# A change to a kernel

A Trainium2 kernel in raw Bass. Each change is traced through the code before it is run; then its result is given, and at the end why.

## The inputs

From the reference program:

~~~python
D_MODEL = 2048
BATCH = 1
SEQ = 256
DEPTH = 1
DEC_BATCH = 8
DEC_SEQ = 4
PAST_LEN = 2048
PAGE_SIZE = 128
MIX_WIDTH = D_MODEL
GLA_WIDTH = MIX_WIDTH // 2
GLA_HEADS = 4
GLA_DV = GLA_WIDTH // GLA_HEADS
GLA_DK = GLA_DV // 2
GLA_GATE_RANK = 16
GLA_TAU = 16.0
GLA_CHUNK = 16
MOBA_WIDTH = MIX_WIDTH - GLA_WIDTH
MOBA_HEADS = 8
MOBA_DH = MOBA_WIDTH // MOBA_HEADS
MOBA_BLOCK = 256
MOBA_TOPK = 3
MOBA_QBLOCK = 16
PEER_HEADS = 8
PEER_NKEYS = 128
PEER_EXPERTS = PEER_NKEYS * PEER_NKEYS
PEER_TOPK = 16
PEER_QDIM = 128
PEER_TOKEN_BLOCK = 128
PLE_DIM = 256
RMS_EPS = 1e-6
IN_WIDTHS = (GLA_HEADS * GLA_DK, GLA_HEADS * GLA_DK, GLA_WIDTH, GLA_WIDTH, GLA_GATE_RANK,
             MOBA_WIDTH, MOBA_WIDTH, MOBA_WIDTH)
IN_TOTAL = sum(IN_WIDTHS)
kernel_name = 'hymba_gla_moba_peer_decode_step'
_drawn_inputs = setup_inputs
def setup_inputs(seed: int = 0) -> dict:
    key = jax.random.key(seed)
    ks = jax.random.split(key, 24)
    n_pages = PAST_LEN // PAGE_SIZE
    n_used = DEC_BATCH * n_pages
    n_phys = n_used + (n_used + 3) // 4
    D = D_MODEL
    gla_k = GLA_HEADS * GLA_DK
    def nrm(k, shape, s=1.0):
        return s * jax.random.normal(k, shape, jnp.float32)
    return {
        'x_prompt': nrm(ks[0], (BATCH, SEQ, D)),
        'x_sample': nrm(ks[1], (DEC_BATCH, DEC_SEQ, D)),
        'cache_k': nrm(ks[2], (DEPTH, n_phys, PAGE_SIZE, MOBA_HEADS, MOBA_DH)),
        'cache_v': nrm(ks[3], (DEPTH, n_phys, PAGE_SIZE, MOBA_HEADS, MOBA_DH)),
        'state_gla': nrm(ks[4], (DEPTH, DEC_BATCH, GLA_HEADS, GLA_DK, GLA_DV)),
        'page_table': jax.random.permutation(ks[5], n_phys)[:n_used].reshape(DEC_BATCH, n_pages).astype(jnp.int32),
        'p_prompt': nrm(ks[6], (DEPTH, BATCH, SEQ, PLE_DIM)),
        'p_sample': nrm(ks[7], (DEPTH, DEC_BATCH, DEC_SEQ, PLE_DIM)),
        'g_mix': 1.0 + nrm(ks[8], (DEPTH, D), 0.1),
        'w_in': nrm(ks[9], (DEPTH, D, IN_TOTAL), D ** -0.5),
        'w_gate_up': nrm(ks[10], (DEPTH, GLA_GATE_RANK, gla_k), GLA_GATE_RANK ** -0.5),
        'b_gate': nrm(ks[11], (DEPTH, gla_k), 0.1),
        'g_gla_out': 1.0 + nrm(ks[12], (DEPTH, GLA_DV), 0.1),
        'w_out': nrm(ks[13], (DEPTH, MIX_WIDTH, D), MIX_WIDTH ** -0.5),
        'g_ffn': 1.0 + nrm(ks[14], (DEPTH, D), 0.1),
        'w_peer_q': nrm(ks[15], (DEPTH, D, PEER_HEADS * PEER_QDIM), D ** -0.5),
        'peer_sub_keys': nrm(ks[16], (DEPTH, PEER_HEADS, 2, PEER_NKEYS, PEER_QDIM // 2), (PEER_QDIM // 2) ** -0.5),
        'peer_u': nrm(ks[17], (DEPTH, PEER_EXPERTS, D), D ** -0.5),
        'peer_v': nrm(ks[18], (DEPTH, PEER_EXPERTS, D), PEER_HEADS ** -0.5),
        'w_ple_gate': nrm(ks[19], (DEPTH, D, D), D ** -0.5),
        'w_ple_proj': nrm(ks[20], (DEPTH, PLE_DIM, D), PLE_DIM ** -0.5),
        'g_final': 1.0 + nrm(ks[21], (D,), 0.1),
    }
def setup_inputs(seed=0):
    import zlib
    import numpy as np
    out = dict(_drawn_inputs(seed))
    spreads = {}
    factors = {}
    for name, (base, spread) in spreads.items():
        noise = np.random.default_rng([zlib.crc32(name.encode()), seed]).standard_normal(out[name].shape)
        drawn = base * np.exp(spread * noise) if base else spread * noise
        out[name] = __import__('jax').numpy.asarray(drawn.astype(out[name].dtype))
    for name, factor in factors.items():
        out[name] = (out[name] * factor).astype(out[name].dtype)
    return out
~~~

## The kernel

This version passes the check below. Parts that the changes do not touch are left out, as marked.

~~~python
from contextlib import ExitStack
import numpy as np
import concourse.bass as bass
from concourse import mybir
F32 = mybir.dt.float32
I32 = mybir.dt.int32
U32 = mybir.dt.uint32
ALU = mybir.AluOpType
ACT = mybir.ActivationFunctionType
AX = mybir.AxisListType
P = 128
D = 2048
KT = D // P
T = 256
DB, TQ = 8, 4
TS = DB * TQ
N = T + TS
PAST, PAGE = 2048, 128
NPG = PAST // PAGE
NBLK = PAST // 256
GH, GDK, GDV = 4, 128, 256
MH, DH = 8, 128
RANK = 16
PH, PK, PKEYS = 8, 16, 128
NEXP = PKEYS * PKEYS
HK = PH * PK
PLE = 256
EPS = 1e-6
NEG = -1e30
LOW = -3e38
SCALE = float(DH) ** -0.5
QG, KG, RG, VG, VM, QM, KM = 0, 4, 8, 16, 24, 32, 40
OT = VG
NIN = 48
NMO = 24
GT3 = (NIN - NMO) // DB
NOUT, NPQ, NPLE = 16, 8, 16
SLOTS = 4
WT = KT * P
WS = WT + KT * RANK
UNITS = 8
NU = 2 * P + TS
LAG = 20
UR, VR = 7, 5
EVEN = 2 * P - LAG
ROWS_AFTER = (0, 0, 0, 0, 0, 0, 0, 0, 3, 3, 3, 3, 3, 3, 3, 3)
GATE_ORDER = (3, 7, 11, 15, 14, 0, 1, 2, 4, 5, 6, 8, 9, 10, 12, 13)
TRANSIENT = 5
EMB_AT = (176, 184, 192, 200, 208, 244, 248, 252, 254)
LEVELS = (1, 2, 3, 4, 5, 6, 7)
NCONST = 12
class Link:
    def __init__(self, eng, sem):
        self.eng, self.sem, self.n, self.turn, self.per = eng, sem, 0, None, 0
    def count(self):
        return self.n if self.turn is None else self.turn * self.per + self.n
    def __call__(self, ins):
        self.n += 1
        ins.then_inc(self.sem, 1)
        self.eng.wait_ge(self.sem, self.count())
    def enter(self, turn, per):
        self.turn, self.per, self.first = turn, per, self.n
    def leave(self, turns):
        assert self.n - self.first == self.per, (self.n - self.first, self.per)
        self.n = self.first + turns * self.per
        self.turn = None
def program(nc, A, O):
    ctx = ExitStack()
    with ctx:
        def sb(name, shape, dt=F32):
            return ctx.enter_context(nc.sbuf_tensor(name, shape, dt))
        def sem(name):
            return ctx.enter_context(nc.semaphore(name))
        xT = sb("xT", [P, KT, N])
        aT = sb("aT", [P, KT, N])
        wring = sb("wring", [P, SLOTS, WS])
        big = sb("big", [P, 28160])
        ident = sb("ident", [P, P])
        ones = sb("ones", [P, P])
        masks = sb("masks", [P, len(LEVELS), P])
        subk = sb("subk", [P, PH, PKEYS])
        states = sb("states", [P, 3, GH * GDV])
        rstd = sb("rstd", [P, N])
        gmix = sb("gmix", [P, KT])
        gffn = sb("gffn", [P, KT])
        gfin = sb("gfin", [P, KT])
        ggla = sb("ggla", [P, 2])
        bgate = sb("bgate", [P, GH])
        pages = sb("pages", [1, DB * NPG], I32)
        small = sb("small", [P, 64])
        ebend = sb("ebend", [P, GH, DB])
        qe = sb("qe", [P, GH, TS])
        tokb = sb("tokb", [TS, DB])
        fold = sb("fold", [P, TS])
        proj = big[:, 0:NIN * N].rearrange("p (j n) -> p j n", n=N)
        vnat = big[:, NIN * N:NIN * N + 3 * D].rearrange("p (t c) -> p t c", c=D)
        kring = big[:, NIN * N + 3 * D:NIN * N + 3 * D + 8 * 1024].rearrange("p (g h k) -> p g h k", g=8, h=MH)
        vring = ([wring[:, SLOTS - 1, j * 1024:(j + 1) * 1024] for j in range(2)] + [states[:, j, :] for j in (1, 2)] +
                 [vnat[:, t, 0:1024] for t in range(3)] + [subk[:, :, :].rearrange("p h k -> p (h k)")])
        flatx = xT[:, :, :].rearrange("p k n -> p (k n)")
        flata = aT[:, :, :].rearrange("p k n -> p (k n)")
        chunk = [r[:, i * GH * N:(i + 1) * GH * N].rearrange("p (h n) -> p h n", n=N)
                 for r in (flatx, flata) for i in range(4)]
        cumb, dist_e, eq, ek, qs, ks = chunk[0:6]
        osq = flatx[:, 0:8 * N].rearrange("p (j n) -> p j n", n=N)
        st = states[:, :, :].rearrange("p s c -> p (s c)")
        gatt, gatt_s, gatt_top = st[:, 0:1024], st[0:TS, 1024:1152], st[:, 1152:1664]
        gtmp, gtmp_s = st[:, 1664:2688], st[0:TS, 2688:2816]
        gsp = st[:, 1024:2048]
        pdist = flata[:, 2304:2688]
        pbias = [flata[:, 2688 + i * 384:3072 + i * 384] for i in range(2)]
        pprob = [flata[:, 3456 + i * 384:3840 + i * 384] for i in range(2)]
        kflat = big[:, NIN * N + 3 * D:NIN * N + 3 * D + 8 * 1024]
        gstate = [kflat[:, i * 1024:(i + 1) * 1024] for i in range(2)]
        vb = [kflat[0:TS, (2 + i) * 1024:(3 + i) * 1024] for i in range(2)]
        kend = kflat[:, 4096:4096 + 3 * 512].rearrange("p (t c) -> p t c", c=512)
        kendT = kflat[:, 5632:5632 + GH * N].rearrange("p (h n) -> p h n", n=N)
        pprobT = [kflat[:, 6784 + i * 384:7168 + i * 384] for i in range(2)]
        late = flatx[:, GH * N:]
        sbias, sprob, sprobT, so = (late[:, a:b] for a, b in ((0, 512), (512, 1024), (1024, 1536), (1536, 2560)))
        sown = late[0:TS, 2560:2560 + DB * TS].rearrange("p (b k) -> p b k", k=TS)
        sownp, sownT = late[0:TS, 2816:2848], late[0:TS, 2848:2880]
        rows = late[:, 2880:3072]
        rowpair = [rows[:, i * TS:(i + 1) * TS] for i in range(2)]
        rowof = [rows[:, (2 + i) * TS:(3 + i) * TS] for i in range(4)]
        torows = late[0:TS, 3072:3072 + 3 * P]
        alike = st[:, 720:720 + P]
        qpad = st[:, 0:MH * 36]
        s8 = st[0:TS, 512:704]
        psum8 = st[:, 704:712]
        cnat = big[:, 0:3 * D].rearrange("p (t c) -> p t c", c=D)
        slot = [big[:, 2 * D + PH * N + k * D:2 * D + PH * N + (k + 1) * D] for k in range(8)]
        o = 10 * D + PH * N
        prod = big[:, o:o + D]
        o += D
        weight = big[:, o:o + 3 * P]
        o += 3 * P
        hid = big[:, o:o + 3 * P]
        o += 3 * P
        eidx = big[:, o:o + 3 * P].bitcast(U32)
        o += 3 * P
        coef = big[:, o:o + 3 * P]
        o += 3 * P
        ghid = big[:, o:o + 3 * P]
        o += 3 * P
        assert o <= 28160
        qpT = big[:, 2 * D:2 * D + PH * N].rearrange("p (h n) -> p h n", n=N)
        wflat = wring[:, :, :].rearrange("p s w -> p (s w)")
        scores01 = wflat[:, 2 * WS:2 * WS + 32 * P].rearrange("p (t a s k) -> p a t s k", t=2, s=2, k=P)
        scores2 = st[:, 0:16 * P].rearrange("p (s a k) -> p s a k", s=2, k=P)
        diag = wflat[:, 2 * WS + 32 * P:2 * WS + 36 * P].rearrange("p (s c) -> p s c", c=P)
        uring = slot[0:7]
        vring2 = [slot[7]] + [wflat[:, k * D:(k + 1) * D] for k in range(2)] + [flata[:, k * D:(k + 1) * D] for k in range(2)]
        topv = st[:, 2560:2560 + 3 * P]
        negm, rsum = st[:, 2048:2048 + 3 * PH], st[:, 2048 + 3 * PH:2048 + 6 * PH]
        r0 = o
        two = big[:, r0:r0 + 2 * P].rearrange("p (s k) -> p s k", k=P)
        r0 += 2 * P
        half = big[:, r0:r0 + 32].rearrange("p (s k) -> p s k", k=16)
        r0 += 32
        halfi = big[:, r0:r0 + 32].bitcast(U32).rearrange("p (s k) -> p s k", k=16)
        r0 += 32
        halff = big[:, r0:r0 + 32].rearrange("p (s k) -> p s k", k=16)
        r0 += 32
        cand = big[:, r0:r0 + 256]
        r0 += 256
# ... lines 167 to 207 left out
        ps = ctx.enter_context(nc.psum_tensor("ps", [P, 8, 512], F32))
        epsc = small[:, 20:21]
        def sems(text):
            return [sem(n) for n in text.split()]
# ... lines 212 to 255 left out
        HS_OUT, HST_MM, HST_OUT, GATES_MM, GATES_OUT, HS_NEW, HS_SQ, SS_MM, SS_OUT, YS_READY = range(1, 11)
        block = ctx.enter_context(nc.Block())
        TT = [(0, P), (P, P), (T, TS)]
        NG = NPG // 4
        W_OUT, W_PQ = NMO // SLOTS, (NMO + NOUT) // SLOTS
        n_pages = A["kT"].shape[0]
        tile_of = lambda j: min(j // P, 2)
        turns = NU // UNITS
        heads = 2 * PH
        tops = [0, 1]
        for i in range(1, heads):
            tops += [i + 1] * (i + 1 < heads) + [heads + i - 1] * (i <= PH)
        exps = []
        for i in range(heads):
            exps += [i] + [heads + i - 2] * (2 <= i <= PH + 1)
        def then_plain(eng):
            eng.sem_inc(waits_over, 1)
        @block.sync
        def _(sp):
# ... lines 275 to 281 left out
            def weights(turn, width, src, first):
                for k in range(SLOTS):
                    sp.wait_ge(w_slots_free, (turn + first) * SLOTS + k + 1)
                    sp.dma_start(wring[:, k, 0:width], src[bass.ds(turn * SLOTS + k, 1), :, :]
                                 .rearrange("a p w -> p (a w)")).then_inc(w_in[k], 16)
            def k_pages(b, *groups):
                for g in groups:
                    sp.wait_ge(k_free, b * NG + g + 1)
                    for pg in range(4):
                        page = sp.value_load(pages[0:1, bass.ds(b * NPG + g * 4 + pg, 1)], min_val=0, max_val=n_pages - 1)
                        sp.dma_start(kring[:, (g % 2) * 4 + pg, :, :].rearrange("p h k -> p (h k)"),
                                     A["kT"][bass.ds(page, 1), :, :].rearrange("a p c -> p (a c)")).then_inc(k_in[g % 2], 16)
            def v_pages(b, *pairs):
                for g in pairs:
                    sp.wait_ge(v_free, b * 2 * NG + g + 1)
                    for pg in range(2):
                        page = sp.value_load(pages[0:1, bass.ds(b * NPG + g * 2 + pg, 1)], min_val=0, max_val=n_pages - 1)
                        sp.dma_start(vring[(g % 4) * 2 + pg],
                                     A["v"][bass.ds(page, 1), :, :].rearrange("a p c -> p (a c)")).then_inc(v_in[g % 4], 16)
            def gla_weights(b, j):
                sp.wait_ge(gproj_free, b * GT3 + j + 1)
                sp.dma_start(wring[:, j, 0:WT], A["w_in"][bass.ds(b * GT3 + j, 1), :, :]
                             .rearrange("a p w -> p (a w)")).then_inc(gproj_in[j], 16)
# ... lines 305 to 368 left out
            sp.dma_start(pleT, A["pleT"]).then_inc(ple_in, 16)
            sp.wait_ge(top_done, tops.index(heads + PH - 1) + 1)
            for k in range(2):
                sp.dma_start(pnat[k], A["w_pp"][:, k, :]).then_inc(ple_in, 16)
            sp.dma_start(gfins, A["g_fins"]).then_inc(ple_in, 16)
            sp.dma_start(alike2, A["alike"]).then_inc(ple_in, 16)
            for p in range(NPLE):
                if p == 0:
                    sp.wait_ge(emb_mm, len(EMB_AT))
# ... lines 378 to 398 left out
            def state_load(b, par):
                pool.dma_start(gstate[par], A["s0"][bass.ds(b, 1), :, :].rearrange("a p c -> p (a c)")).then_inc(state_in[par], 16)
            def state_store(b, par):
                pool.wait_ge(state_new, b + 1)
                then_plain(pool)
                pool.dma_start(O["s_new"][bass.ds(b, 1), :, :].rearrange("a p c -> p (a c)"), gstate[par]).then_inc(state_out, 16)
                pool.wait_ge(state_out, (b + 1) * 16)
                then_plain(pool)
# ... lines 407 to 426 left out
            def gather_v(j):
                before = j - VR
                if before >= 0:
                    pool.wait_ge(pe_units, before + 1)
                then_plain(pool)
                pool.indirect_dma_start(vring2[j % VR], None, A["vt"],
                                        bass.IndirectOffsetOnAxis(ap=eidx[:, j:j + 1], axis=0)).then_inc(vt_in[j % VR], 16)
# ... lines 434 to 451 left out
        def _(act):
# ... lines 453 to 455 left out
            def root(n):
                act.wait_ge(sum_sq, n)
                act.activation(rstd[:, :], ps[:, 7, 0:N], ACT.Sqrt, bias=epsc, scale=1.0 / D).then_inc(roots, 1)
            def copy_out(i, first, dst):
                for k in range(SLOTS):
                    act.wait_ge(w_slots_free, (i + first) * SLOTS + k + 1 + SLOTS)
                    act.activation(dst[:, bass.ds(i * SLOTS + k, 1), :].rearrange("p a n -> p (a n)"), ps[:, k, 0:N],
                                   ACT.Copy).then_inc(banks_free, 1)
            def values_out(q0):
                for t, (lo, n) in enumerate(TT):
                    for q in range(2):
                        m = 6 * (q0 == 0) + 2 * t + q
                        act.wait_ge(vt_done, m + 1)
                        act.activation(vnat[0:n, t, (q0 + q) * 512:(q0 + q + 1) * 512], ps[0:n, m % 4, :], ACT.Copy).then_inc(vt_out, 1)
# ... lines 470 to 488 left out
            def gla_out(b, j):
                act.wait_ge(gproj_free, b * GT3 + j + 1 + GT3)
                act.activation(proj[:, bass.ds(b * GT3 + j, 1), :].rearrange("p a n -> p (a n)"), ps[:, 3, 0:N], ACT.Copy).then_inc(gbank_free, 1)
# ... lines 492 to 511 left out
            def decays(m):
                n = N if m < 2 else T
                act.wait_ge(exps_in, m + 1)
                act.activation(eq[:, :, 0:n], dist_e[:, :, 0:n], ACT.Relu, scale=-1.0)
                own(act.activation(ek[:, :, 0:n], dist_e[:, :, 0:n], ACT.Relu))
                act.activation(eq[:, :, 0:n], eq[:, :, 0:n], ACT.Exp, scale=-1.0)
                act.activation(ek[:, :, 0:n], ek[:, :, 0:n], ACT.Exp, scale=-1.0).then_inc(exps_out, 1)
            def prompt_exps(h):
                s = h % 2
                if h >= 2:
                    act.wait_ge(pq_s, h - 1)
                act.activation(pbias[s], pdist, ACT.Copy, scale=2.0 ** (-8.0 * (h + 1) / MH)).then_inc(pb_done, 1)
                act.wait_ge(pq_s, h + 1)
                for q, (lo, n) in enumerate(((0, P), (P, 2 * P))):
                    act.activation(pprob[s][:, lo:lo + n], pprob[s][:, lo:lo + n], ACT.Exp, bias=small[:, 4 * s + q:4 * s + q + 1],
                                   accum_out=small[:, 8 + 4 * s + q:9 + 4 * s + q]).then_inc(pe_done, 1)
            def prompt_copies(h):
                act.wait_ge(pt_mm, h + 1)
                act.activation(pprobT[h % 2], ps[:, 7, 0:384], ACT.Copy).then_inc(pt_out, 1)
                act.wait_ge(po_mm, h + 1)
                act.activation(proj[:, OT + 8 + h, 0:T], ps[:, 7, 0:T], ACT.Copy).then_inc(po_out, 1)
            act.wait_ge(late_in, 16)
            for m in range(len(LEVELS) + 1):
                decays(m)
                if m == 0:
                    for t, (lo, n) in enumerate(TT):
                        act.wait_ge(kend_t, t + 1)
                        act.activation(kend[0:n, t, :], ps[0:n, 4 + t, :], ACT.Copy).then_inc(kend_out, 1)
                prompt_exps(m)
                if m:
                    prompt_copies(m - 1)
            prompt_copies(MH - 1)
            for h in range(GH):
                act.wait_ge(og_out, 2 * h + 2)
                act.activation(osq[:, 2 * h:2 * h + 2, :], proj[:, OT + 2 * h:OT + 2 * h + 2, :], ACT.Square).then_inc(og_sq, 1)
            for h in range(GH):
                act.wait_ge(og_ssum, h + 1)
                act.activation(ek[:, h, :], ps[:, 6 + h % 2, 0:N], ACT.Sqrt, bias=epsc, scale=1.0 / GDV).then_inc(og_rt, 1)
            root(2)
            act.wait_ge(gs_mm, 1)
            own(act.activation(gsp[:, 0:512], ps[:, 4, :], ACT.Copy))
            act.activation(gsp[:, 512:1024], ps[:, 5, :], ACT.Copy).then_inc(gs_out, 1)
            def query_copied(h):
                act.wait_ge(query_mm, h + 1)
                act.activation(qpT[:, h, :], ps[:, h % 2, 0:N], ACT.Copy).then_inc(query_out, 1)
            def scores_copied(h):
                act.wait_ge(score_mm, h + 1)
                for hf in range(2):
                    act.activation(scores01[:, h, :, hf, :], ps[:, 2 + 2 * (h % 2) + hf, 0:2 * P].rearrange("p (t k) -> p t k", k=P),
                                   ACT.Copy).then_inc(score_out, 1)
            def turned(t):
                for q in range(4):
                    act.wait_ge(cn_mm, 4 * t + q + 1)
                    act.activation(cnat[:, t, q * 512:(q + 1) * 512], ps[:, 4 + q, :], ACT.Copy).then_inc(cn_out, 1)
            def exponentials(head):
                c = slice(head * PK, (head + 1) * PK)
                act.wait_ge(top_done, tops.index(head) + 1)
                act.activation(weight[:, c], topv[:, c], ACT.Exp, bias=negm[:, head:head + 1],
                               accum_out=rsum[:, head:head + 1]).then_inc(exp_done, 1)
            def gelu(turn_):
                c = slice(turn_ * UNITS, (turn_ + 1) * UNITS)
                act.wait_ge(u_read, (turn_ + 1) * UNITS)
                act.activation(ghid[:, c], hid[:, c], ACT.Gelu).then_inc(gelu_done, 1)
            query_copied(0)
            scores_copied(0)
            turned(0)
            for h in range(1, NPQ):
                query_copied(h)
                if h >= 2:
                    scores_copied(h - 1)
                if h == 3:
                    exponentials(0)
                if h == 6:
                    gelu(0)
            scores_copied(NPQ - 1)
            turned(1)
            act.wait_ge(states_gone, 1)
            act.wait_ge(kv_stored, 16 * 5)
            for q in range(4):
                act.wait_ge(score_mm, PH + q + 1)
                act.activation(scores2[:, q // 2, 4 * (q % 2):4 * (q % 2) + 4].rearrange("p a k -> p (a k)"), ps[:, q, :], ACT.Copy).then_inc(score_out, 1)
            turned(2)
            def embedding_out(m):
                act.wait_ge(emb_mm, m + 1)
                if m < 4:
                    act.activation(cnat[:, 0, m * 512:(m + 1) * 512], ps[:, 1 + m % 3, :], ACT.Copy).then_inc(emb_out, 1)
                elif m == 4:
                    act.activation(embs, ps[:, 1 + m % 3, :], ACT.Copy).then_inc(emb_out, 1)
                else:
                    act.wait_ge(u_read, 2 * P)
                    act.activation(cnat[:, 1, (m - 5) * 512:(m - 4) * 512], ps[:, 1 + m % 3, :], ACT.Copy).then_inc(emb_out, 1)
            def diagonals(a, b):
                for j in range(a, b):
                    act.wait_ge(coef_done, j // UNITS + 1)
                    if j >= 4:
                        act.wait_ge(pe_units, j - 3)
                    token, n = (ident, P) if j < 2 * P else (fold, TS)
                    act.activation(diag[:, j % 4, 0:n], token[:, :], ACT.Copy, scale=coef[:, j:j + 1]).then_inc(diag_set, 1)
                    if j - 2 in EMB_AT[:-1]:
                        embedding_out(EMB_AT.index(j - 2))
            def natural_out(t):
                act.wait_ge(pe_units, (t + 1) * P)
                for c in range(4):
                    act.activation(ynat[t][:, c * 512:(c + 1) * 512], ps[:, 4 * t + c, :], ACT.Copy).then_inc(yn_out, 1)
            def square(j):
                act.wait_ge(el_done, j + 1)
                if j >= 2:
                    act.wait_ge(sq_summed, j - 1)
                act.activation(pairs(sqr[j % 2]), emb[:, GATE_ORDER[j], :, :], ACT.Square).then_inc(sqr_done, 1)
            for turn_ in range(2 * heads):
                if turn_ >= 2:
                    diagonals((turn_ - 2) * UNITS, (turn_ - 1) * UNITS)
                    if turn_ - 2 == P // UNITS:
                        natural_out(0)
                if turn_ % 2 == 0 and turn_ > 0:
                    exponentials(turn_ // 2)
                if turn_ % 2 and 2 <= turn_ // 2 <= PH + 1:
                    exponentials(heads + turn_ // 2 - 2)
                if turn_:
                    gelu(turn_)
            diagonals(2 * P - 2 * UNITS, 2 * P)
            embedding_out(len(EMB_AT) - 1)
            natural_out(1)
            gelu(2 * heads)
            done = 2 * P
            for j in range(NPLE):
                diagonals(done, done + ROWS_AFTER[j])
                done += ROWS_AFTER[j]
                act.wait_ge(tile_mm, j + 1)
                if j >= 2:
                    act.wait_ge(gate_done, j - 1)
                act.activation(gate[j % 2], ps[:, 4 + j % 4, 0:T], ACT.Sigmoid).then_inc(sig_done, 1)
                if j:
                    square(j - 1)
                if j in (0, 3, 6):
                    gelu(2 * heads + 1 + j // 3)
            square(NPLE - 1)
            act.wait_ge(ssq_mm, 1)
            act.activation(rstd[:, 0:T], ps[:, 3, 0:T], ACT.Sqrt, bias=epsc, scale=1.0 / D).then_inc(roots, 1)
            diagonals(done, NU)
            act.wait_ge(pe_units, NU)
            act.wait_ge(u_read, NU)
            act.activation(hs, ps[:, 0, :], ACT.Copy).then_inc(sample_step, 1)
            act.wait_ge(sample_step, HST_MM)
            act.activation(hsT, ps[:, 1, :], ACT.Copy).then_inc(sample_step, 1)
            act.wait_ge(sample_step, GATES_MM)
            act.activation(gates, ps[:, 2, :], ACT.Sigmoid).then_inc(sample_step, 1)
            act.wait_ge(sample_step, HS_NEW)
            act.activation(junk, hs, ACT.Square, accum_out=ssum).then_inc(sample_step, 1)
            act.wait_ge(sample_step, SS_MM)
            act.activation(ssum, ps[:, 1, 0:1], ACT.Sqrt, bias=epsc, scale=1.0 / D).then_inc(sample_step, 1)
        @block.tensor
        def _(pe):
            for s_, n in ((w_slots_free, SLOTS), (banks_free, SLOTS), (k_free, 2), (v_free, 4), (sot_out, 1),
                          (gproj_free, GT3), (gbank_free, 1)):
                pe.sem_inc(s_, n)
            def sum_squares(n):
                pe.wait_ge(sq_added, n)
                pe.matmul(ps[:, 7, 0:N], ones[:, :], rstd[:, :], start=True, stop=True).then_inc(sum_sq, 1)
            def tiles(i, first, rhs, normed_first=None):
                for k in range(SLOTS):
                    pe.wait_ge(w_in[k], (i + first + 1) * 16)
                    pe.wait_ge(banks_free, (i + first) * SLOTS + k + 1)
                    for kt in range(KT):
                        if k == 0 and normed_first is not None:
                            pe.wait_ge(normed, normed_first + kt + 1)
                        mm = pe.matmul(ps[:, k, 0:N], wring[:, k, kt * P:(kt + 1) * P], rhs[:, kt, :],
                                       start=(kt == 0), stop=(kt == KT - 1))
                    mm.then_inc(w_slots_free, 1)
            pe.wait_ge(ones_set, 1)
            sum_squares(1)
            pe.wait_ge(const_in, 16 * NCONST)
            for kt in range(KT):
                pe.wait_ge(normed, kt + 1)
                mm = pe.matmul(ps[0:RANK, 6, 0:N], wz[:, kt, :], aT[:, kt, :], start=(kt == 0), stop=(kt == KT - 1))
            mm.then_inc(z_done, 1)
            pe.wait_ge(z_out, 1)
            for h in range(GH):
                mm = pe.matmul(ps[:, 4 + h, 0:N], wgu[:, h * P:(h + 1) * P], zT, start=True, stop=True)
            mm.then_inc(gate_mm, 1)
            with pe.Fori(0, NMO // SLOTS) as i:
                tiles(i, 0, aT)
            def turn_values(q0):
                for t, (lo, n) in enumerate(TT):
                    for q in range(2):
                        m = 6 * (q0 == 0) + 2 * t + q
                        if m >= 4:
                            pe.wait_ge(vt_out, m - 3)
                        for f in range(4):
                            mm = pe.transpose(ps[0:n, m % 4, f * P:(f + 1) * P], proj[:, VG + 4 * (q0 + q) + f, lo:lo + n], ident[:, :])
                        mm.then_inc(vt_done, 1)
            pe.wait_ge(banks_free, SLOTS + NMO)
            turn_values(2)
            pe.wait_ge(vt_out, 6)
            def pages_scores(b, g):
                if g == 0:
                    pe.wait_ge(qp_done, b + 1)
                pe.wait_ge(k_in[g % 2], (b * 2 + g // 2 + 1) * 64)
                for h in range(MH):
                    for j in range(4):
                        mm = pe.matmul(ps[j * TS:(j + 1) * TS, 0, g * PAGE:(g + 1) * PAGE], qpad[:, h * TS:(h + 1) * TS],
                                       kring[:, (g % 2) * 4 + j, h, :], start=(h == 0), stop=(h == MH - 1), tile_position=(0, j * TS))
                mm.then_inc(k_free, 1)
                if g == NG - 1:
                    for h in range(MH):
                        mm = pe.matmul(ps[0:TS, 1, 0:TS], qpad[:, h * TS:(h + 1) * TS], proj[:, KM + h, T:N], start=(h == 0), stop=(h == MH - 1))
                    mm.then_inc(qk_done, 1)
            def block_sums(b):
                pe.wait_ge(psum_in, b + 1)
                for a in range(2):
                    mm = pe.matmul(ps[0:TS, 2, a:NBLK:2], rowpair[a], psum8[:, 0:NG], start=True, stop=True)
                mm.then_inc(bsum_mm, 1)
            def masks_back(b):
                pe.wait_ge(sel_in, b + 1)
                for a in range(2):
                    mm = pe.matmul(ps[:, 2, 0:NG], torows[:, a * P:(a + 1) * P], s8[:, 40 + a:48:2], start=(a == 0), stop=(a == 1))
                mm.then_inc(sel_mm, 1)
            def row_maxima(b):
                pe.wait_ge(max_in, b + 1)
                for j in range(4):
                    mm = pe.matmul(ps[0:TS, 2, j:j + 1], rowof[j], psum8[:, 4:5], start=True, stop=True)
                mm.then_inc(max_mm, 1)
            def maximum_back(b):
                pe.wait_ge(top_in, b + 1)
                pe.matmul(ps[:, 2, 0:1], torows[:, 2 * P:3 * P], s8[:, 48:49], start=True, stop=True).then_inc(top_mm, 1)
            def turn(b):
                pe.wait_ge(sx_done, 2 * b + 2)
                then_plain(pe)
                for g in range(NG):
                    pe.transpose(ps[:, 4, g * P:(g + 1) * P], sprob[:, g * PAGE:(g + 1) * PAGE], ident[:, :])
                pe.transpose(ps[0:TS, 5, 0:TS], sownp, ident[0:TS, 0:TS]).then_inc(pT_mm, 1)
                pe.matmul(ps[:, 2, 0:1], alike, small[:, 17:18], start=True, stop=False)
                pe.matmul(ps[:, 2, 0:1], torows[:, 2 * P:3 * P], small[0:TS, 19:20], start=False, stop=True).then_inc(den_mm, 1)
            def gla_tile(b, j, second):
                if not second:
                    pe.wait_ge(gproj_in[j], (b + 1) * 16)
                    pe.wait_ge(gbank_free, b * GT3 + j + 1)
                for kt in range(KT // 2 * second, KT // 2 * (1 + second)):
                    mm = pe.matmul(ps[:, 3, 0:N], wring[:, j, kt * P:(kt + 1) * P], aT[:, kt, :],
                                   start=(kt == 0), stop=(kt == KT - 1))
                if second:
                    mm.then_inc(gproj_free, 1)
            def values(b, early):
                pe.wait_ge(pT_out, 2 * b + 2)
                for g in range(2 * NG):
                    if g == NG:
                        early(b)
                    if g == NG + 2:
                        gla_tile(b, 2, 1)
                    pe.wait_ge(v_in[g % 4], (b * 2 + g // 4 + 1) * 32)
                    for c in range(2):
                        for pg in range(2):
                            j = 2 * (g % 2) + pg
                            mm = pe.matmul(ps[j * TS:(j + 1) * TS, 6 + c, :], sprobT[:, (g // 2) * P + j * TS:(g // 2) * P + (j + 1) * TS],
                                           vring[2 * (g % 4) + pg][:, c * 512:(c + 1) * 512], start=(g < 2), stop=(g >= 2 * NG - 2 and j > 0),
                                           tile_position=(0, j * TS))
# ... lines 768 to 771 left out
            def own_heads(b):
                pe.wait_ge(so_out, 2 * b + 2)
                pe.wait_ge(sot_out, b + 1)
                for h in range(MH):
                    mm = pe.matmul(ps[:, 1, TS + h * TQ:TS + (h + 1) * TQ], so[:, h * DH:(h + 1) * DH], fold[:, h * TQ:(h + 1) * TQ], start=True, stop=True)
                mm.then_inc(sot_mm, 1)
            def request(b, heads=True, following=2):
                gla_tile(b, 0, 0)
                if following > 0:
# ... lines 781 to 789 left out
                maximum_back(b)
                if heads:
                    own_heads(b - 1)
                gla_tile(b, 1, 1)
                turn(b)
                gla_tile(b, 2, 0)
                def early(b):
                    if following > 1:
                        pages_scores(b + 2, 0)
                    if following > 0:
                        block_sums(b + 1)
# ... lines 801 to 804 left out
            block_sums(0)
            request(0, heads=False)
            with pe.Fori(1, DB - 2) as b:
                request(b)
# ... lines 809 to 841 left out
            def prompt_scores(h):
                if h:
                    pe.wait_ge(pq_s, h)
                pe.matmul(ps[:, 6, 0:P], proj[:, QM + h, 0:P], proj[:, KM + h, 0:P], start=True, stop=True)
                pe.matmul(ps[:, 6, P:3 * P], proj[:, QM + h, P:T], proj[:, KM + h, 0:T], start=True, stop=True).then_inc(pq_mm, 1)
# ... lines 847 to 894 left out
            def out_half(k, half):
                for kt in range(8 * half, 8 * half + 8):
                    if not half:
                        pe.wait_ge(og_done, kt + 1)
                    mm = pe.matmul(ps[:, k, 0:N], wring[:, k, kt * P:(kt + 1) * P], proj[:, OT + kt, :], start=(kt == 8), stop=(kt == 7))
                if not half:
                    mm.then_inc(w_slots_free, 1)
# ... lines 902 to 915 left out
            def query_tile(h):
                pe.wait_ge(w_in[h % 2], (NMO + NOUT) // SLOTS * 16 + (h // 2 + 1) * 16)
                if h >= 2:
                    pe.wait_ge(query_out, h - 1)
                for kt in range(KT):
                    if h == 0:
                        pe.wait_ge(normed, KT + kt + 1)
                    mm = pe.matmul(ps[:, h % 2, 0:N], wring[:, h % 2, kt * P:(kt + 1) * P], aT[:, kt, :], start=(kt == 0), stop=(kt == KT - 1))
                mm.then_inc(query_mm, 1)
# ... lines 925 to 995 left out
            def back(t):
                pe.wait_ge(yn_out, 4 * t + 4)
                for kt in range(KT):
                    mm = pe.transpose(ps[:, 4 * t + kt // 4, (kt % 4) * P:(kt % 4 + 1) * P], ynat[t][:, kt * P:(kt + 1) * P], ident[:, :])
                mm.then_inc(yt_mm, 1)
# ... lines 1001 to 1009 left out
            def sample_residual():
                pe.wait_ge(yt_out, 1)
                for f in range(4):
                    for c in range(4):
                        pe.matmul(ps[c * TS:(c + 1) * TS, 0, f * P:(f + 1) * P], xT[:, 4 * c + f, T:N], ident[:, :],
                                  start=(f == 0), stop=False, tile_position=(0, c * TS), skip_group_check=True)
            def sample_rows(a, b):
                for j in range(a, b):
                    pe.wait_ge(diag_set, j + 1)
                    pe.wait_ge(vt_in[j % VR], (j // VR + 1) * 16)
                    for c in range(4):
                        mm = pe.matmul(ps[c * TS:(c + 1) * TS, 0, :], diag[:, j % 4, 0:TS], vring2[j % VR][:, c * 512:(c + 1) * 512],
                                       start=False, stop=(j == NU - 1), tile_position=(0, c * TS), skip_group_check=True)
                    mm.then_inc(pe_units, 1)
            def gate_tile(j):
                pe.wait_ge(*wple_in[j])
                if j >= 4:
                    pe.wait_ge(sig_done, j - 3)
                for kt in range(KT):
                    mm = pe.matmul(ps[:, 4 + j % 4, 0:T], homes[j][:, kt * P:(kt + 1) * P], xT[:, kt, 0:T], start=(kt == 0), stop=(kt == KT - 1))
                mm.then_inc(tile_mm, 1)
# ... lines 1031 to 1041 left out
            done = 2 * P
            for j in range(NPLE):
                gate_tile(j)
                sample_rows(done, done + ROWS_AFTER[j])
                done += ROWS_AFTER[j]
            pe.wait_ge(sq_summed, NPLE)
            pe.matmul(ps[:, 3, 0:T], ones[:, :], sqa, start=True, stop=True).then_inc(ssq_mm, 1)
            sample_rows(done, NU)
# ... lines 1050 to 1067 left out
        def _(dve):
            own = Link(dve, dve_own)
            dve.memset(epsc, EPS).then_inc(eps_set, 1)
            def normalise(n, src, dst, gain, then):
                dve.wait_ge(roots, n)
                own(dve.reciprocal(rstd[:, :], rstd[:, :]))
                for kt in range(KT):
                    dve.scalar_tensor_tensor(out=dst[:, kt, :], in0=src[:, kt, :], scalar=gain[:, kt:kt + 1],
                                             in1=rstd[:, :], op0=ALU.mult, op1=ALU.mult).then_inc(then, 1)
            def add_square(x_):
                own(dve.tensor_tensor(sqt, x_, x_, ALU.mult))
                own(dve.tensor_tensor(rstd[:, :], rstd[:, :], sqt, ALU.add))
# ... lines 1080 to 1109 left out
            def queries(b):
                dve.tensor_copy(qpad.rearrange("p (h x) -> p h x", x=TS + TQ)[:, :, 0:TQ],
                                proj[:, QM:QM + MH, bass.ds(T + b * TQ, TQ)]).then_inc(qp_done, 1)
# ... lines 1113 to 1145 left out
            def heads_out(b):
                dve.wait_ge(sot_mm, b + 1)
                dve.tensor_copy(proj[:, OT + 8:OT + 16, bass.ds(T + b * TQ, TQ)],
                                ps[:, 1, TS:2 * TS].rearrange("p (h t) -> p h t", t=TQ)).then_inc(sot_out, 1)
# ... lines 1150 to 1168 left out
            def distances(m):
                B = 2 << m
                n = N if m < 2 else T
                blocks = lambda a: a.rearrange("p (c x) -> p c x", x=B)
                for h in range(GH):
                    src = blocks(cumb[:, h, 0:n])
                    ins = dve.tensor_tensor(blocks(dist_e[:, h, 0:n]), src, src[:, :, B // 2 - 1:B // 2].broadcast_to([P, n // B, B]), ALU.subtract)
                ins.then_inc(exps_in, 1)
            def decayed(m):
                n = N if m < 2 else T
                dve.wait_ge(exps_out, m + 1)
                dve.tensor_tensor(qs[:, :, 0:n], proj[:, QG:QG + 4, 0:n], eq[:, :, 0:n], ALU.mult)
                dve.tensor_tensor(ks[:, :, 0:n], proj[:, KG:KG + 4, 0:n], ek[:, :, 0:n], ALU.mult).then_inc(lev_in, 1)
                dve.wait_ge(lev_in, m + 2)
# ... lines 1183 to 1201 left out
            def own_values(b):
                dve.tensor_scalar(vb[b % 2], vnat[0:TS, 2, 0:1024], tokb[:, b:b + 1], None, ALU.mult).then_inc(vb_done, 1)
            def request_state(b):
                dve.wait_ge(state_mm, b + 1)
                dve.tensor_copy(proj[:, OT:OT + 8, T + b * TQ:T + (b + 1) * TQ], ps[:, 3, 0:8 * TQ].rearrange("p (j t) -> p j t", t=TQ))
                for h in range(GH):
                    s_ = gstate[b % 2][:, h * GDV:(h + 1) * GDV]
                    ins = dve.scalar_tensor_tensor(out=s_, in0=s_, scalar=ebend[:, h, b:b + 1],
                                                   in1=ps[:, 4 + h // 2, (h % 2) * GDV:(h % 2 + 1) * GDV], op0=ALU.mult, op1=ALU.add)
                ins.then_inc(state_new, 1)
# ... lines 1212 to 1220 left out
            def prompt_probabilities(h):
                s = h % 2
                dve.wait_ge(pe_done, 2 * h + 2)
                own(dve.reciprocal(small[:, 8 + 4 * s:10 + 4 * s], small[:, 8 + 4 * s:10 + 4 * s]))
                dve.tensor_scalar(pprob[s][:, 0:P], pprob[s][:, 0:P], small[:, 8 + 4 * s:9 + 4 * s], None, ALU.mult)
                dve.tensor_scalar(pprob[s][:, P:3 * P], pprob[s][:, P:3 * P], small[:, 9 + 4 * s:10 + 4 * s], None, ALU.mult).then_inc(pp_done, 1)
# ... lines 1227 to 1294 left out
            def top_lists(head):
                scores = scores01[:, head % PH, head // PH] if head < heads else scores2[:, :, head - heads]
                own(dve.tensor_copy(two, scores))
                then_plain(dve)
                top16([two[:, s] for s in range(2)], [half[:, s] for s in range(2)], [halfi[:, s] for s in range(2)])
                own(dve.tensor_copy(halff, halfi))
            def top_pairs(head):
                column = head * PK
                own(dve.tensor_tensor(cand.rearrange("p (i j) -> p i j", j=16),
                                      half[:, 0, :].rearrange("p (i o) -> p i o", o=1).broadcast_to([P, 16, 16]),
                                      half[:, 1, :].rearrange("p (o j) -> p o j", o=1).broadcast_to([P, 16, 16]), ALU.add))
                then_plain(dve)
                top16([cand], [top1], [pos1])
                dve.tensor_scalar(posi[:, 0], pos1, 4, None, ALU.logical_shift_right)
                dve.tensor_copy(topv[:, column:column + PK], top1)
                dve.tensor_scalar(negm[:, head:head + 1], top1[:, 0:1], -1.0, None, ALU.mult)
                own(dve.tensor_scalar(posi[:, 1], pos1, 15, None, ALU.bitwise_and))
                own(dve.tensor_copy(posf, posi))
                for s in range(2):
                    ins = dve.tensor_tensor(onehot[:, s], iota16.rearrange("p (o i) -> p o i", o=1).broadcast_to([P, 16, 16]),
                                            posf[:, s].rearrange("p (k o) -> p k o", o=1).broadcast_to([P, 16, 16]), ALU.is_equal)
                own(ins)
                for s in range(2):
                    ins = dve.tensor_tensor(onehot[:, s], onehot[:, s], halff[:, s].rearrange("p (o i) -> p o i", o=1).broadcast_to([P, 16, 16]), ALU.mult)
                own(ins)
                own(dve.tensor_reduce(exf[:, 0:2], onehot, AX.X, ALU.add))
                own(dve.scalar_tensor_tensor(out=exf[:, 2], in0=exf[:, 0], scalar=float(PKEYS), in1=exf[:, 1], op0=ALU.mult, op1=ALU.add))
                dve.tensor_copy(eidx[:, column:column + PK], exf[:, 2]).then_inc(top_done, 1)
            def weights_of(head):
                c = slice(head * PK, (head + 1) * PK)
                dve.wait_ge(exp_done, exps.index(head) + 1)
                own(dve.reciprocal(rsum[:, head:head + 1], rsum[:, head:head + 1]))
                own(dve.tensor_scalar(weight[:, c], weight[:, c], rsum[:, head:head + 1], None, ALU.mult))
            def coefficients(turn_):
                c = slice(turn_ * UNITS, (turn_ + 1) * UNITS)
                dve.wait_ge(gelu_done, turn_ + 1)
                dve.tensor_tensor(coef[:, c], weight[:, c], ghid[:, c], ALU.mult).then_inc(coef_done, 1)
            def dots(a, b):
                for j in range(a, b):
                    dve.wait_ge(u_in[j % UR], (j // UR + 1) * 16)
                    if j:
                        dve.wait_ge(u_read, j)
                    dve.tensor_tensor_reduce(prod, uring[j % UR], cnat[:, tile_of(j), :], 1.0, 0.0, ALU.mult, ALU.add,
                                             hid[:, j:j + 1]).then_inc(u_read, 1)
            def quarters(x):
                for g in range(1, 4):
                    part = slice(TS * g, TS * g + TS)
                    ins = dve.tensor_copy(x[part, 2 * P:2 * P + TS], x[part, 2 * P + TS * g:2 * P + TS * g + TS])
                return ins
            def add_back(t):
                lo, n = TT[t]
                dve.wait_ge(yt_mm, t + 1)
                for q in range(4):
                    x_ = xT[:, 4 * q:4 * q + 4, lo:lo + n]
                    ins = dve.tensor_tensor(x_, x_, ps[:, 4 * (t % 2) + q, :].rearrange("p (k n) -> p k n", n=P)[:, :, 0:n], ALU.add)
                ins.then_inc(yt_out, 1)
            dve.wait_ge(score_out, 2)
            top_lists(0)
            top_pairs(0)
            dve.wait_ge(cn_out, 4)
            for i in range(heads):
                j0 = i * PK
                more, rest = i + 1 < heads, 1 <= i <= PH
                if i + 1 < PH:
                    dve.wait_ge(score_out, 2 * i + 4)
                dots(j0, j0 + 2)
                if more:
                    top_lists(i + 1)
                dots(j0 + 2, j0 + 6)
                if more:
                    top_pairs(i + 1)
                if i:
                    coefficients(2 * i - 1)
                weights_of(i)
                dots(j0 + 6, j0 + 10)
                if rest:
                    dve.wait_ge(score_out, 2 * PH + 4)
                    top_lists(heads + i - 1)
                coefficients(2 * i)
                dots(j0 + 10, j0 + 14)
                if rest:
                    top_pairs(heads + i - 1)
                if 2 <= i <= PH + 1:
                    weights_of(heads + i - 2)
                if i == PH + 1:
                    dve.wait_ge(top_done, len(tops) - (heads - 2 - i))
                    quarters(eidx).then_inc(late_idx, 1)
                    own(quarters(weight))
                    add_back(0)
                dots(j0 + 14, j0 + 16)
            def gated(j):
                e_ = emb[:, GATE_ORDER[j], :, :]
                if j == 0:
                    dve.wait_ge(emb_out, len(EMB_AT))
                dve.wait_ge(sig_done, j + 1)
                dve.tensor_tensor(e_, e_, pairs(gate[j % 2]), ALU.mult).then_inc(gate_done, 1)
                dve.wait_ge(gate_done, j + 1)
                dve.tensor_tensor(e_, e_, pairs(xT[:, GATE_ORDER[j], 0:T]), ALU.add).then_inc(el_done, 1)
                if j:
                    square_added(j - 1)
            def square_added(j):
                dve.wait_ge(sqr_done, j + 1)
                if j == 0:
                    dve.tensor_copy(sqa, sqr[0]).then_inc(sq_summed, 1)
                else:
                    dve.wait_ge(sq_summed, j)
                    dve.tensor_tensor(sqa, sqa, sqr[j % 2], ALU.add).then_inc(sq_summed, 1)
            coefficients(2 * heads - 1)
            dots(2 * P, 2 * P + 8)
            add_back(1)
            coefficients(2 * heads)
            dots(2 * P + 8, 2 * P + 16)
            gated(0)
            coefficients(2 * heads + 1)
            dots(2 * P + 16, 2 * P + 19)
            gated(1)
            dots(2 * P + 19, 2 * P + 22)
            gated(2)
            dots(2 * P + 22, 2 * P + 24)
            gated(3)
            coefficients(2 * heads + 2)
            dots(2 * P + 24, 2 * P + 27)
            gated(4)
            dots(2 * P + 27, 2 * P + 30)
            gated(5)
            dots(2 * P + 30, NU)
            gated(6)
            coefficients(2 * heads + 3)
            for j in range(7, NPLE):
                gated(j)
            square_added(NPLE - 1)
            dve.wait_ge(roots, 3)
            own(dve.reciprocal(rstd[:, 0:T], rstd[:, 0:T]))
            for j in range(NPLE):
                dve.scalar_tensor_tensor(out=emb[:, j, :, :], in0=emb[:, j, :, :], scalar=gfin[:, j:j + 1], in1=pairs(rstd[:, 0:T]),
                                         op0=ALU.mult, op1=ALU.mult).then_inc(y_ready, 1)
            dve.wait_ge(sample_step, HST_MM)
            dve.wait_ge(sample_step, GATES_OUT)
            own(dve.tensor_tensor(gates, gates, embs, ALU.mult))
            dve.tensor_tensor(hs, hs, gates, ALU.add).then_inc(sample_step, 1)
            dve.wait_ge(sample_step, SS_OUT)
            own(dve.reciprocal(ssum, ssum))
            dve.scalar_tensor_tensor(out=hs, in0=hs, scalar=ssum, in1=gfins, op0=ALU.mult, op1=ALU.mult).then_inc(sample_step, 1)
def _weight_tiles(w):
    r, c = w.shape
    return w.reshape(r // P, P, c // P, P).transpose(2, 1, 0, 3).reshape(c // P, P, -1)
def _features(x):
    return x.T.reshape(-1, P, x.shape[0]).transpose(1, 0, 2)
def _constants():
    s, t = np.arange(P)[:, None], np.arange(P)[None, :]
    masks = [((s >> m) == (t >> m)) & ((s >> (m - 1)) % 2 == 0) & ((t >> (m - 1)) % 2 == 1) for m in LEVELS]
    q, k = np.arange(P)[:, None], np.arange(T)[None, :]
    dist = [np.where(q + P * i >= k, k - q - P * i, NEG) for i in range(2)]
    slope = 2.0 ** (-8.0 * np.arange(1, MH + 1) / MH)
    row_slope, row_q = np.repeat(slope, TQ)[:, None], np.tile(np.arange(TQ), MH)[:, None]
    past = (row_slope * (np.arange(PAST)[None, :] - PAST - row_q)).reshape(TS, NPG // 4, 4, PAGE).transpose(2, 0, 1, 3).reshape(P, -1)
    row = np.arange(P)[:, None]
    of_query = row % TS == np.arange(TS)
    pair = [of_query & (row // 64 == a) for a in range(2)]
    page = [of_query & (row // TS == j) for j in range(4)]
    tok = np.arange(TS)
    own = [np.where((tok // TQ == b) & (tok % TQ <= row_q), row_slope * (tok % TQ - row_q), NEG) for b in range(DB)]
    f = lambda a: np.ascontiguousarray(a, dtype=np.float32)
    return {
        "ident": f(np.eye(P)),
        "masks": f(np.stack(masks, 1)),
        "pdist": f(np.concatenate([dist[0][:, 0:P], dist[1]], 1)),
        "sbias": f(past),
        "sown": f(np.stack(own, 1)),
        "rows": f(np.concatenate(pair + page, 1)),
        "torows": f(np.concatenate([pair[0].T, pair[1].T, of_query.T], 1)),
        "alike": f(row % TS == row.T % TS),
        "tokb": f(tok[:, None] // TQ == np.arange(DB)),
        "fold": f(np.arange(P)[:, None] % TS == tok),
    }
def kernel(**inputs):
    import concourse.bacc as bacc
    from concourse.bass_utils import run_bass_kernel_spmd
    x = {k: np.asarray(v) for k, v in inputs.items()}
    w_in = x["w_in"][0]
    c = np.cumsum([0, 512, 512, 1024, 1024, RANK, 1024, 1024, 1024])
    col = lambda i: w_in[:, c[i]:c[i + 1]]
    gain = lambda g: g.reshape(-1, P).T
    tokens = np.concatenate([x["x_prompt"].reshape(T, D), x["x_sample"].reshape(TS, D)])
    ple = np.concatenate([x["p_prompt"].reshape(T, PLE), x["p_sample"].reshape(TS, PLE)])
    arrays = {
        "xT": _features(tokens),
        "pleT": _features(ple),
        "w_in": _weight_tiles(np.concatenate([col(0), col(1), col(3), col(2), col(7), col(5), col(6)], 1)),
        "w_z": col(4).reshape(KT, P, RANK).transpose(1, 0, 2),
        "w_gu": x["w_gate_up"][0],
        "b_gate": gain(x["b_gate"][0]),
        "g_mix": gain(x["g_mix"][0]),
        "g_ffn": gain(x["g_ffn"][0]),
        "g_fin": gain(x["g_final"]),
        "g_gla": gain(x["g_gla_out"][0]),
        "w_out": _weight_tiles(x["w_out"][0]),
        "w_pq": _weight_tiles(x["w_peer_q"][0]),
        "w_ple": _weight_tiles(x["w_ple_gate"][0]),
        "w_plen": x["w_ple_gate"][0].reshape(KT, P, D),
        "g_fins": np.repeat(x["g_final"].reshape(4, 1, 512), TS, axis=1).reshape(P, 512),
        "w_pp": x["w_ple_proj"][0].reshape(PLE // P, P, D).transpose(1, 0, 2),
        "subk": x["peer_sub_keys"][0].transpose(1, 3, 0, 2).reshape(P, PH, PKEYS),
        "u": x["peer_u"][0],
        "vt": x["peer_v"][0],
        "kT": x["cache_k"][0].transpose(0, 3, 2, 1).reshape(-1, DH, MH * PAGE),
        "v": x["cache_v"][0].reshape(-1, PAGE, MH * DH),
        "pages": x["page_table"].reshape(1, DB * NPG),
        "s0": x["state_gla"][0].transpose(0, 2, 1, 3).reshape(DB, GDK, GH * GDV),
        **_constants(),
    }
    arrays = {"in_" + k: np.ascontiguousarray(v) for k, v in arrays.items()}
    outs = {"y": (P, 2, KT * P), "y_s": (P, 512), "k_new": (P, MH, N), "v_new": (N, MH * DH), "s_prompt": (GDK, GH * GDV), "s_new": (DB, GDK, GH * GDV)}
    nc = bacc.Bacc("TRN2", target_bir_lowering=False, num_devices=1)
    A = {k[3:]: nc.dram_tensor(k, v.shape, mybir.dt.from_np(v.dtype), kind="ExternalInput").ap() for k, v in arrays.items()}
    O = {k: nc.dram_tensor("out_" + k, list(v), F32, kind="ExternalOutput").ap() for k, v in outs.items()}
    program(nc, A, O)
    r = run_bass_kernel_spmd(nc, [arrays], core_ids=[0]).results[0]
    y = r["out_y"].reshape(P, 2, KT, P).transpose(1, 3, 2, 0).reshape(T, D)
    y_s = r["out_y_s"].reshape(4, TS, 512).transpose(1, 0, 2).reshape(TS, D)
    k_new = r["out_k_new"].transpose(2, 1, 0)
    v_new = r["out_v_new"].reshape(N, MH, DH)
    state = lambda s: s.reshape(-1, GDK, GH, GDV).transpose(0, 2, 1, 3)[None]
    return (y.reshape(1, T, D), y_s.reshape(DB, TQ, D), k_new[:T].reshape(1, 1, T, MH, DH),
            v_new[:T].reshape(1, 1, T, MH, DH), state(r["out_s_prompt"]), k_new[T:].reshape(1, DB, TQ, MH, DH),
            v_new[T:].reshape(1, DB, TQ, MH, DH), state(r["out_s_new"]))
~~~

## The check

Each version is built for the chip and then run in the instruction-level simulator with its race detector on. The run must end, and the outputs must be finite and agree with the reference within bounds. A version can fail by a data race, a semaphore race, a deadlock, NaN or inf, wrong values, a read of memory that it has not written, or a refusal by the build. The simulator fills memory that was never written with NaN and refuses most reads of bytes that still belong to an earlier tile.

## Change 1, to the kernel above

~~~diff
--- before.py
+++ after.py
@@ -43,7 +43,7 @@
 LAG = 20
 UR, VR = 7, 5
 EVEN = 2 * P - LAG
-ROWS_AFTER = (0, 0, 0, 0, 0, 0, 0, 0, 3, 3, 3, 3, 3, 3, 3, 3)
+ROWS_AFTER = (0, 0, 0, 0, 0, 0, 0, 0, 0, 0, 3, 5, 5, 5, 5, 5)
 GATE_ORDER = (3, 7, 11, 15, 14, 0, 1, 2, 4, 5, 6, 8, 9, 10, 12, 13)
 TRANSIENT = 5
 EMB_AT = (176, 184, 192, 200, 208, 244, 248, 252, 254)
@@ -643,8 +643,8 @@
                 act.activation(gate[j % 2], ps[:, 4 + j % 4, 0:T], ACT.Sigmoid).then_inc(sig_done, 1)
                 if j:
                     square(j - 1)
-                if j in (0, 3, 6):
-                    gelu(2 * heads + 1 + j // 3)
+                if j in (0, 3, 8):
+                    gelu(2 * heads + 1 + (j + 1) // 3)
             square(NPLE - 1)
             act.wait_ge(ssq_mm, 1)
             act.activation(rstd[:, 0:T], ps[:, 3, 0:T], ACT.Sqrt, bias=epsc, scale=1.0 / D).then_inc(roots, 1)
@@ -1419,8 +1419,9 @@
             gated(5)
             dots(2 * P + 30, NU)
             gated(6)
+            gated(7)
             coefficients(2 * heads + 3)
-            for j in range(7, NPLE):
+            for j in range(8, NPLE):
                 gated(j)
             square_added(NPLE - 1)
             dve.wait_ge(roots, 3)
~~~

### Trace

1. The hunks.
 - `ROWS_AFTER` is read by ACT (`diagonals`) and PE (`sample_rows`). It touches `diag`, `vring2`, bank 0, `diag_set`, `pe_units`.
 - ACT's gelu condition and index change. They touch `hid`, `ghid`, `u_read`, `gelu_done`.
 - DVE runs `gated(7)` before `coefficients(2 * heads + 3)`. It touches `emb`, `gate[1]`, `gate_done`, `el_done`, `sq_summed`, `coef_done`.

2. `ROWS_AFTER` totals. The old tuple sums to 8*3 = 24, so `done` ends at 280. The new one sums to 3 + 5*5 = 28, so `done` ends at 284. NU = 256 + 32 = 288. ACT finishes with `diagonals(done, NU)` and PE with `sample_rows(done, NU)`, so both cover 256..287 once. Both engines read the same tuple, so `diag_set` and `pe_units` still number the same rows.

3. Are the coefficients available where rows are now drawn? At j = 10 ACT asks for rows 256..258, so `coef_done` must reach 256//8+1 = 33, which `coefficients(32)` supplies. At j = 11 rows 259..263 need 33. At j = 12 rows 264..268 need 34, and at j = 13 rows 269..273 need 34 and 35. At j = 14 rows 274..278 need 35. At j = 15 rows 279..283 need 35 and then 36 from row 280. The value 36 comes from `coefficients(35)`, since `2 * heads + 3` = 35. This closes only if `coefficients(35)` runs, which depends on the gelu calls.

4. The gelu index, with heads = 2*PH = 16. Before the loop ACT has made gelu(0) to gelu(31), then `gelu(2 * heads)` = gelu(32), so `gelu_done` is 33. In the loop:
 - j = 0: 33 + (1)//3 = 33.
 - j = 3: 33 + 4//3 = 34.
 - j = 8: 33 + 9//3 = 36.

 The old last trip was j = 6: 33 + 2 = 35. Turn 35 is therefore no longer computed, and turn 36 is asked for. `turns = NU // UNITS` is 36, so the legal turns are 0..35.

5. What does gelu(36) do? Its slice is columns 288..295 of `hid`. `hid` is 3*P = 384 wide, so nothing is out of bounds at build. Before the activation stands `act.wait_ge(u_read, (turn_ + 1) * UNITS)` = 37*8 = 296. The printed increments of `u_read` are one per j in `dots`, and the dots calls end at `dots(2 * P + 30, NU)`. That gives 288 in total. The body of `gather_u` is left out. The printed `dve.wait_ge(u_read, j)` before each dot and ACT's waits for `2 * P` and `NU` treat the semaphore as exactly the count of dots. So 296 is not reached and columns 288.. are never read.

6. Does every engine get that far, or is something met earlier?
 - At j = 3, gelu(34) needs `u_read` 280. `dots(2 * P + 22, 2 * P + 24)` gives it after `gated(2)`, which needs `sig_done` 3, already issued at j = 2. DVE's `gated(3)` needs `sig_done` 4, which ACT posts at j = 3 ahead of the gelu.
 - `coefficients(34)` needs `gelu_done` 35, given by gelu(34).
 - At j = 8, ACT needs `gate_done` 7 (from `gated(6)`), posts `sig_done` 9, and enters `square(7)`. That waits `el_done` 8 (from `gated(7)`) and `sq_summed` 6. The moved `gated(7)` runs before the coefficient wait and needs only `sig_done` 8, so it supplies `el_done` 8. Its `square_added(6)` needs `sqr_done` 7, posted by ACT at j = 7.

 With `gated(7)` moved, ACT passes `square(7)` and reaches gelu(36).

7. The state there. ACT waits for `u_read` 296, holding 288. DVE stands at `coefficients(35)`, where `dve.wait_ge(gelu_done, turn_ + 1)` asks for 36. `gelu_done` is 35, and only ACT's gelu increments it. PE goes on through gate tiles up to `sample_rows(256, 259)` at j = 10, where `pe.wait_ge(diag_set, j + 1)` wants 257, and ACT never issues that diagonal. All three are stopped for good.

8. Remaining place: later row consumption keeps `vring2` slots occupied longer. `gather_v` waits `pe_units`, so reuse stays guarded. The loads into `homes[j]`, with their waits, are left out and cannot be judged. If any of them waits on a row now drawn later, that too would be a stall.

9. Weighing. No printed access loses its ordering before j = 8. The fault is on every schedule: an ACT wait for 296 on a counter that ends at 288, with turn 35's gelu missing, so DVE's wait for `gelu_done` 36 is also unmet. The forecast is that the run stops without finishing.

Verdict before the run: it deadlocks (chance of passing: 2 in 100).

### Result

The version deadlocked.

~~~text
DeadlockException: Deadlock detected!
simulate(): machine quiescent with 9 timeline(s) still parked — deadlock:
  The program has branches, so an instruction said to be still to come may never run.
  Core 0: ACT is stuck at I-6238 (Activation, kernel.py:574): u_read (Sem222) is 288 and must be >= 296. Everything found on this core that adds to it has run; DVE I-15200 (ISA, kernel.py:1337) is the last in program order.
  Core 0: DVE is stuck at I-14465 (TensorTensor, kernel.py:1331): gelu_done (Sem223) is 35 and must be >= 36. ACT I-6238 (Activation, kernel.py:574) would add 1, but ACT is stuck at it.
  Core 0: SP is stuck at I-1906 (DMACopy, kernel.py:389): pe_units (Sem226) is 256 and must be >= 284. PE I-10554 (Matmult, kernel.py:1021) would add 1, but comes 4 instructions after I-10550, where PE is stuck; 31 more instructions would add to it.
  Core 0: PE is stuck at I-10550 (EventSemaphore, just before kernel.py:1021): diag_set (Sem225) is 256 and must be >= 257. ACT I-6247 (Activation, kernel.py:609) would add 1, but comes 7 instructions after I-6238, where ACT is stuck; 31 more instructions would add to it.
  Core 0: PL is stuck at I-4743 (EventSemaphore, just before kernel.py:432): pe_units (Sem226) is 256 and must be >= 257. PE I-10554 (Matmult, kernel.py:1021) would add 1, but comes 4 instructions after I-10550, where PE
~~~

## Trying a fix

Steps 4, 5 and 7 found this: ACT's `u_read` 288 against 296 is turn 36, and DVE's `gelu_done` 35 against 36 is the absent turn 35. Dividing `j` itself by 3 supplies 33, 34 and 35, keeping trip 8.

~~~diff
--- before.py
+++ after.py
@@ -645,5 +645,5 @@
                     square(j - 1)
                 if j in (0, 3, 8):
-                    gelu(2 * heads + 1 + (j + 1) // 3)
+                    gelu(2 * heads + 1 + j // 3)
             square(NPLE - 1)
             act.wait_ge(ssq_mm, 1)
~~~

At trip 8 the wait becomes `u_read` 288, which the dots reach, so `gelu_done` reaches 36 and `coefficients(35)` feeds the last rows. At j = 11, row 263 waits for `pe_units` 260; `gate_tile(11)` needs only `sig_done` 8, so PE can serve row 259 meanwhile. SP had stopped at 284, a count reached after j = 15. The left-out loads, on which later trips may depend, remain the main risk; a pass is likely. Chance of passing: 88 in 100.

The patched version passed the check.

The run confirms the patch, which was not run on a chip. It cures the fault, adds no ordering and gives up none of the change. The forecast says "`gate_tile(11)` needs only `sig_done` 8", but that tile also runs `pe.wait_ge(*wple_in[j])`, and the loads behind it are left out. The pass covers the new `ROWS_AFTER`, the later gelu and the earlier `gated(7)` together; it proves no hunk alone.

## Why change 1 failed

The deciding rule comes from the code and the message: a wait above the total of all increments is never met, whatever the schedule. Before the change, trips 0, 3 and 6 with `j // 3` gave turns 33, 34 and 35, each once, and the last wait was the 288 that the dots supply. The Trainium skill's page "Debugging Trainium Hangs" names unsatisfiable semaphore waits as a cause of hangs, so a chip would stall too (not run).

The trace in hindsight. The forecast of a deadlock was right, and steps 4, 5 and 7 decided it. Step 5 leaned on the left-out `gather_u` not adding to `u_read`; the message settles that, since everything found that adds to it has run. Step 8 left the loads into `homes` open. Its "that too would be a stall" is too strong: by itself, a wait on a row drawn later stops the run only if that row in turn depends on the waiting load or on something that comes after it on the same engine. SP's wait for `pe_units` stands in a left-out line, so its purpose is not shown, but the message has it parked behind PE. The patched version, with the new `ROWS_AFTER` and the moved `gated(7)`, passed, so in the simulator neither stalls.

To carry over. When a call's turn number is computed from a loop index and the trip that makes the call is moved, evaluate the expression at every trip that calls it. Check that each turn occurs once and that its wait does not exceed the total of the increments.
